# A change to a kernel

A Trainium2 kernel in raw Bass. Each change is traced through the code before it is run; then its result is given, and at the end why.

## The inputs

From the reference program:

~~~python
D_MODEL = 1024
BATCH = 1
SEQ = 1024
DEPTH = 2
CHUNK = 64
N_META = 16
HEAD_DIM = 64
N_GROUPS = 4
GROUP_W = D_MODEL // N_GROUPS
MIX_W = N_GROUPS * GROUP_W
CONV_K = 3
SWA_HEADS = GROUP_W // HEAD_DIM
SWA_KV_HEADS = SWA_HEADS // 2
SWA_GQA = SWA_HEADS // SWA_KV_HEADS
SWA_WINDOW = 128
SWA_WIN_CHUNKS = SWA_WINDOW // CHUNK
ROPE_THETA = 500000.0
ROPE_DIMS = HEAD_DIM // 4
RET_HEADS = GROUP_W // HEAD_DIM
RET_THETA = 10000.0
RET_EPS = 1e-6
RWKV_HEADS = GROUP_W // HEAD_DIM
DECAY_LORA = 32
A_LORA = 32
V_LORA = 32
G_LORA = 64
RWKV_GN_EPS = 64e-5
D_FF = 256 * round(8 * D_MODEL / 3 / 256)
LN_EPS = 1e-5
ALPHA = (2 * DEPTH) ** 0.25
BETA = (8 * DEPTH) ** -0.25
CONV_P = 3 * GROUP_W
SWA_P = SWA_HEADS * HEAD_DIM + 2 * SWA_KV_HEADS * HEAD_DIM
RET_P = 4 * GROUP_W
RWKV_SIZES = (GROUP_W, GROUP_W, GROUP_W, DECAY_LORA, A_LORA, G_LORA)
RWKV_P = sum(RWKV_SIZES)
IN_SIZES = (CONV_P, SWA_P, RET_P, RWKV_P)
IN_P = sum(IN_SIZES)
~~~

The reference program's inputs, by name, type and shape:

~~~text
x: float32 [1, 1024, 1024]
meta_tokens: float32 [16, 1024]
ln_in_g: float32 [1024]
ln_in_b: float32 [1024]
w_in: float32 [2, 1024, 3200]
conv_w: float32 [2, 3, 256]
swa_sinks: float32 [2, 4]
rwkv_mu: float32 [2, 896]
rwkv_w0: float32 [2, 256]
rwkv_w_up: float32 [2, 32, 256]
rwkv_a0: float32 [2, 256]
rwkv_a_up: float32 [2, 32, 256]
rwkv_g_up: float32 [2, 64, 256]
rwkv_k_k: float32 [2, 256]
rwkv_k_a: float32 [2, 256]
rwkv_r_k: float32 [2, 4, 64]
rwkv_gn_w: float32 [2, 256]
rwkv_gn_b: float32 [2, 256]
rwkv_v0: float32 [1, 256]
rwkv_v_down: float32 [1, 256, 32]
rwkv_v_up: float32 [1, 32, 256]
w_out: float32 [2, 1024, 1024]
ln1_g: float32 [2, 1024]
ln1_b: float32 [2, 1024]
ffn_w_up: float32 [2, 1024, 5632]
ffn_conv_w: float32 [2, 3, 5632]
ffn_w_down: float32 [2, 2816, 1024]
ln2_g: float32 [2, 1024]
ln2_b: float32 [2, 1024]
~~~

## The kernel

This version passes the check below. Parts that the changes do not touch are left out, as marked.

~~~python
from contextlib import ExitStack
import concourse.bass as bass
import numpy as np
from concourse import mybir
F32 = mybir.dt.float32
ALU = mybir.AluOpType
ACT = mybir.ActivationFunctionType
AX = mybir.AxisListType
DEPTH, D, META, SEQ = 2, 1024, 16, 1024
TOK = META + SEQ
P = 128
KD = D // P
D_FF = 2816
KF = D_FF // P
NUP = 2 * KF
# ... lines 16 to 20 left out
SLOTS = 5
CHUNKS = [(0, META + 2 * P)] + [(META + 2 * P * c, 2 * P) for c in range(1, 4)]
NCH = len(CHUNKS)
CW = CHUNKS[0][1]
NU = DEPTH * NCH
NT = 1 + SEQ // P
TILES = [(0, META)] + [(META + P * j, P) for j in range(SEQ // P)]
def layer_of(u):
    return u // NCH
def chunk_of(u):
    return CHUNKS[u % NCH]
def span_of(u, ph):
# ... lines 33 to 38 stand in the diff
    return span_of(u, 1)[1] if name[:2] == "dn" else chunk_of(u)[1]
def tiles_of(u):
    c = u % NCH
# ... lines 42 to 48 left out
IN_TILES = ["lo", "r0", "r1", "k0", "k1", "v0", "v1", "cc0", "cx0", "cb0", "cc1", "cx1", "cb1",
            "rq0", "rq1", "rk0", "rk1", "rv0", "rv1", "rg0", "rg1", "sq0", "sq1", "sk", "sv"]
N_IN = len(IN_TILES)
# ... lines 52 to 82 left out
RWKV_START, INPUT_START, SIDE_START, ATTENTION_START = 12, 14, 20, 31
def all_blocks():
    out = [(0, name) for name in in_order(0)] + [(1, name) for name in RET_PART]
# ... lines 86 to 96 stand in the diff
WARM = 22
LAST_VAR = 12
DOWN_ENDS = {(KF * m + KF - 1) // KD: m for m in range(KD)}
BLOCKS = all_blocks()
AT = {key: i for i, key in enumerate(BLOCKS)}
assert len(AT) == len(BLOCKS)
# ... lines 103 to 105 left out
FREED = []
_n = [0, 0]
for _u, _name in BLOCKS:
    _n[by_vector(_name)] += 1
    FREED.append(_n[by_vector(_name)])
def all_uses():
    out = []
    for u, name in BLOCKS:
        l = layer_of(u)
        if name in IN_TILES:
            out.append((l, IN_TILES.index(name), u, name, None))
# ... lines 117 to 123 stand in the diff
USES = all_uses()
LEVELS = 5
def levels_of(j):
    return 3 if j == 0 else LEVELS
def groups_of(u):
    tiles = tiles_of(u)
    return [tiles[:1], tiles[1:]] if u % NCH == 0 else [tiles]
# ... lines 131 to 136 left out
C_AT = {}
# ... lines 138 to 140 left out
P_SIZES = dict(mu=7, w0=2, a0=2, v0=2, k_k=2, k_a=2, r_k=2, gn_w=2, gn_b=2, conv=6, ffn=3 * NUP, sink=4,
               up=256, vdown=64, vup=256, ln1=2 * KD, ln2=2 * KD)
P_AT = {}
for _c, _s in P_SIZES.items():
    P_AT[_c] = sum(P_SIZES[m] for m in P_AT)
NP_COLS = sum(P_SIZES.values())
ROW = {name: i for i, name in enumerate(
# ... lines 148 to 156 left out
    for _ in main:
# ... lines 158 to 162 left out
def rest(*sides):
    live = list(sides)
    while live:
        live = [side for side in live if next(side, "ended") != "ended"]
def advance(program, steps):
    for _ in range(steps):
# ... lines 169 to 173 left out
    for _ in range(ATTENTION_START - SIDE_START - 11 if u == 0 else 0):
        yield
def late(steps, program):
    for _ in range(steps):
        yield
    yield from program
def build(nc, x, meta, weights, params, ln_in, ln_rows, consts, tables, out):
    with ExitStack() as ctx:
        def sb(name, cols):
            return ctx.enter_context(nc.sbuf_tensor(name, [P, cols], F32))
        hT = sb("hT", KD * TOK)[:, :].rearrange("p (k t) -> p k t", k=KD)
        vfirst = sb("vfirst", 2 * TOK)[:, :].rearrange("p (k t) -> p k t", k=2)
        slots = sb("slots", SLOTS * 1024)[:, :].rearrange("p (s w) -> p s w", s=SLOTS)
        rows = sb("rows", NROW * (CW + 2))[:, :].rearrange("p (r t) -> p r t", r=NROW)
        last7 = sb("last7", 14)[:, :].rearrange("p (b r) -> p b r", b=2)
        kbuf = sb("kbuf", 2 * WIN)[:, :].rearrange("p (b s) -> p b s", b=2)
        vbuf = sb("vbuf", 2 * WIN)[:, :].rearrange("p (b s) -> p b s", b=2)
        Vw = sb("Vw", 4 * P)[:, :].rearrange("p (b m k) -> p b m k", b=2, m=2)
# ... lines 192 to 198 stand in the diff
        scr = sb("scr", 3 * CW)
        sqb = scr[:, :].rearrange("p (b t) -> p b t", b=3)
        sqsum, rstdT, meanT = sb("sqsum", CW), sb("rstdT", CW), sb("meanT", CW)
        wset = sb("wset", 5632)
        Zb = sb("Zb", 256)[:, :].rearrange("p (b t k) -> p b t k", b=2, t=2)
        YW = sb("YW", 768)
# ... lines 205 to 214 left out
        S1 = wset[:, 2048:3072].rearrange("p (i h m s) -> p i h m s", i=2, h=4, m=2)
# ... lines 216 to 219 left out
        S2 = [t.rearrange("p (h m s) -> p h m s", h=4, m=2) for t in (wset[:, 4608:5120], scr[:, 0:512])]
# ... lines 221 to 247 left out
        eps_ln, eps_ret, eps_gn = (con[:, C_AT["eps"] + i:C_AT["eps"] + i + 1] for i in range(3))
        psum = ctx.enter_context(nc.psum_tensor("psum", [P, 8, 512], F32))
# ... lines 250 to 255 stand in the diff
            return small[:, at[0] - n:at[0]]
        bn3, mv3, sd3, rstd3 = ([small_cols(n) for _ in range(3)] for n in (12, 2, 1, 1))
        PCp = small_cols(36).rearrange("p (t c) -> p t c", t=2)
        ws1, ws2, ws3 = (small_cols(12) for _ in range(3))
        bn_end, mv_end = small_cols(96).rearrange("p (i s) -> p i s", i=2), small_cols(4).rearrange("p (i s) -> p i s", i=2)
        sd_end, rstd_end, warm = small_cols(2), small_cols(2), small_cols(1)
        mx, nm, rsum, es, den, rden, sk4 = (small_cols(4) for _ in range(7))
        def sem(name):
            return ctx.enter_context(nc.semaphore(name))
# ... lines 265 to 270 stand in the diff
            "w_y", "w_yc", "w_cent", "w_sq", "w_ssq", "w_sd", "w_norm", "w_yT", "w_yTc", "w_mix",
            "r_tr", "r_kc", "r_vc", "r_sc", "r_sm", "r_state", "r_o", "r_oc", "r_ssq", "r_sd", "r_mix",
            "a_kept", "a_window", "a_vt", "a_vtc", "a_sc", "a_scm", "a_max", "a_exp", "a_es", "a_pn", "a_pt", "a_ptc",
# ... lines 274 to 276 left out
        s_slot = [sem(f"slot{i}_loaded") for i in range(SLOTS)]
# ... lines 278 to 284 left out
        def load_input(j, eng):
            src = x[0, P * (j - 1):P * j, :] if j else meta
            eng.dma_start(input_rows(j), src.rearrange("s (k d) -> s k d", k=KD)).then_inc(s_x[j], 16)
# ... lines 288 to 295 left out
        def part(l, h):
# ... lines 297 to 312 left out
        def _(sp):
            def turn_retention(u):
                n, r = chunk_of(u)[1], ROW["rq0"]
                sp.wait_ge(S["r_rope"], 4 * u)
                sp.wait_ge(S["evA"], FREED[AT[u, "rk1"]])
                for dst, src in turned(raw[:, 0:4, 0:n], rows[:, r:r + 4, 2:2 + n]):
                    sp.dma_start(dst, src).then_inc(S["r_turn"], 16)
            def turn_attention(u):
                n, r, t = chunk_of(u)[1], ROW["sq0"], TEMP["tq0"]
                sp.wait_ge(S["smallV"], SMALL_FREED[u, "bo1"])
                sp.wait_ge(S["evA"], FREED[AT[u, "sq1"]])
                for dst, src in turned(gT[:, t:t + 2, 0:n], rows[:, r:r + 2, 2:2 + n]):
                    sp.dma_start(dst, src).then_inc(S["a_turn"], 16)
            def turn_key(u):
                n = chunk_of(u)[1]
                sp.wait_ge(S["evA"], FREED[AT[u, "sk"]])
                for dst, src in turned(temp("tk", n), temp("sk", n)):
                    sp.dma_start(dst, src).then_inc(S["k_turn"], 16)
            first = C_AT["first_end"]
            load_input(1, sp)
            sp.dma_start(con[:, :first], consts[:, :first]).then_inc(S["in_ident"], 16)
            load_input(0, sp)
            load_input(2, sp)
            sp.dma_start(ln_in_sb[:, :], ln_in).then_inc(S["in_first"], 16)
            for i, (l, which, u, name, q) in enumerate(USES):
                if i >= SLOTS:
                    _, _, u0, name0, q0 = USES[i - SLOTS]
                    if q0 is None or q0 in (10, 21):
                        sp.wait_ge(S["blk"], AT[u0, name0] + 1)
                    else:
                        sp.wait_ge(S["down_k"], 20 * u0 + q0 + (0 if q0 > 10 else 1))
                    if name0 == "rk1":
                        turn_retention(u0)
                    if name0 == "sq1":
# ... lines 347 to 353 stand in the diff
                    sp.dma_start(con[:, first:], consts[:, first:]).then_inc(S["in_con"], 16)
                if name == ("rg1" if u == 1 else "lo"):
                    t0, n = chunk_of(u)
                    if u:
                        sp.wait_ge(S["a_rope"], 3 * u)
                        sp.wait_ge(S["r_rope"], 4 * u)
# ... lines 360 to 366 stand in the diff
                    sp.dma_start(par[:, NP_COLS:], params[1]).then_inc(S["in_par"], 16)
        @block.gpsimd
        def _(g):
# ... lines 370 to 375 left out
            def rwkv(u):
                for gi, group in enumerate(groups_of(u)):
# ... lines 378 to 383 left out
                    g.tensor_tensor(S1g, S1g, unit, ALU.add).then_inc(S["w_unit"], 1)
# ... lines 385 to 388 left out
                    g.tensor_tensor(TTg[:, :, 0], TTg[:, :, 0], unit, ALU.add).then_inc(S["w_pool"], 1)
            def store(u):
                for i, (uu, j, off) in enumerate(last_tiles()):
                    if uu == u:
                        if u == NU - 1:
                            g.wait_ge(S["end_tile"], j - NT + 3)
                        else:
# ... lines 396 to 405 stand in the diff
            for b in range(2):
                g.wait_ge(s_out[b], 16 * (len(last_tiles()) // 2))
        @block.scalar
        def _(a):
            act = a.activation
            def evac(u, name, dst, func=ACT.Copy, bias=None, parts=P):
                i, n = AT[u, name], width(u, name)
                a.wait_ge(S["blk"], i + 1)
                kw = {} if bias is None else dict(bias=bias[:parts])
                act(dst[:parts], psum[:parts, i % 2, :n], func, **kw).then_inc(S["evA"], 1)
            def input_tile(j):
                t0, n = TILES[j]
# ... lines 418 to 430 left out
            def ln_squares(i):
                t0, n = span_of(i // 2, i % 2)
                for m in range(KD):
                    a.wait_ge(S["ln_cent"], KD * nth_norm(i) + m + 1)
                    if m >= 3:
                        a.wait_ge(S["ln_sqs"], 7 * nth_norm(i) + max(m - 3, 1))
                    act(sqb[:, m % 3, :n], hT[:, m, t0:t0 + n], ACT.Square).then_inc(S["ln_sq"], 1)
                    yield
            def ln_root(i):
                n = span_of(i // 2, i % 2)[1]
                a.wait_ge(S["n_var"], nth_norm(i) + 1)
                act(rstdT[:, :n], bank(VAR_BANK)[:, :n], ACT.Sqrt, bias=eps_ln).then_inc(S["n_var_out"], 1)
            def ln_affine(i):
                u, ph = divmod(i, 2)
                t0, n = span_of(u, ph)
                gb = pcs(u, "ln2" if ph else "ln1")
                for m in range(KD):
                    a.wait_ge(S["ln_norm"], KD * nth_norm(i) + m + 1)
                    act(hT[:, m, t0:t0 + n], hT[:, m, t0:t0 + n], ACT.Identity, bias=gb[:, KD + m:KD + m + 1],
                        scale=gb[:, m:m + 1]).then_inc(S["ln_hT"], 1)
            def small(u, name, dst, func=ACT.Copy, bias=None, parts=P):
# ... lines 452 to 454 left out
                act(dst[:parts], psum[:parts, SMALL_BANK[name], :n], func, **kw).then_inc(S["smallA"], 1)
            def project(u):
                n, l = chunk_of(u)[1], layer_of(u)
                squares = ln_squares(2 * (u - 1)) if u else iter(())
                def feature(name):
                    i = AT[u, name]
                    a.wait_ge(S["blk"], i + 1)
                    act(last7[:, u % 2, MIXED.index(name):MIXED.index(name) + 1], psum[:, i % 2, n - 1:n], ACT.Copy)
                    act(row(name, n), psum[:, i % 2, :n], ACT.Copy).then_inc(S["evA"], 1)
# ... lines 464 to 513 left out
            def values(u):
                n = chunk_of(u)[1]
                i, first = AT[u, "sv"], n - 2 * P
# ... lines 517 to 528 left out
            def copy_parts(l, dst, col):
                src = psum[:, R0:R0 + 2, col:col + 256]
# ... lines 531 to 538 left out
            def rwkv(u):
                for gi, group in enumerate(groups_of(u)):
# ... lines 541 to 544 left out
                    if ng == 2:
                        for i in range(2):
                            src = psum[:, R0 + 2 * i:R0 + 2 * i + 2, :]
# ... lines 548 to 550 left out
                        for i in range(2):
                            src = psum[:, R0 + 2 * i:R0 + 2 * i + 2, :]
# ... lines 553 to 632 left out
            def side(u):
                tiles = tiles_of(u)
                before, n = tiles_before(u), chunk_of(u)[1]
                for i, (j, off, n_) in enumerate(tiles):
# ... lines 637 to 644 left out
                    act(mixT[:, 4:6, off:off + n_], o, ACT.Copy).then_inc(S["r_oc"], 1)
                    yield
                a.wait_ge(S["r_ssq"], u + 1)
                act(rsd[:, :, :n], psum[:, BX:BX + 2, :n], ACT.Sqrt, bias=eps_ret, scale=1.0 / HD).then_inc(S["r_sd"], 1)
# ... lines 649 to 654 left out
                act(Vw[:WIN - P, :, 1], vt[:WIN - P, :, 1], ACT.Copy).then_inc(S["a_vtc"], 1)
                yield
                for i, (j, off, n_) in enumerate(tiles):
# ... lines 658 to 674 left out
                    act(mixT[:, 2:4, off:off + n_], bank(BX)[:, 0:2 * n_].rearrange("p (g s) -> p g s", g=2),
                        ACT.Copy).then_inc(S["a_mix"], 1)
                    yield
            def finish_tiles(u):
                for i, (uu, j, off) in enumerate(last_tiles()):
                    if uu == u:
# ... lines 681 to 683 left out
                        act(obuf[:, i % 2, 0:512], bank(BX), ACT.Copy).then_inc(S["end_a"], 1)
                        yield
                        yield
            def ffn(u):
                n = span_of(u, 0)[1]
                if u + 1 < NU:
                    a.wait_ge(S["r_rope"], 4 * (u + 1) + 4)
# ... lines 691 to 696 stand in the diff
                        a.wait_ge(S["fconv"], NUP * u + f - 3)
                    act(buf[:, 0:2], last2[:, (u - 1) % 2, f, :] if u % NCH else c("zero"), ACT.Copy)
                    a.wait_ge(S["blk"], i + 1)
                    act(last2[:, u % 2, f, :], psum[:, i % 2, n - 2:n], ACT.Copy)
                    act(buf[:, 2:2 + n], psum[:, i % 2, :n], ACT.Copy).then_inc(S["evA"], 1)
# ... lines 702 to 744 left out
        def _(pe):
            mm = pe.matmul
            used = [0]
            def next_slot():
                i = used[0]
                used[0] += 1
                pe.wait_ge(s_slot[i % SLOTS], 16 * (i // SLOTS + 1))
                return slots[:, i % SLOTS, :]
            def bank_free(i):
                if i >= 2:
                    pe.wait_ge(freed_sem(i - 2), FREED[i - 2])
            def transpose(dst, src, n):
                return pe.transpose(dst, src, ident[:n, :n])
            def feature(u, name, pairs, steps_after=()):
                i, n = AT[u, name], width(u, name)
                bank_free(i)
                for k, (lhsT, rhs) in enumerate(pairs):
                    ins = mm(psum[:, i % 2, :n], lhsT, rhs, start=k == 0, stop=k == len(pairs) - 1)
                    if k in steps_after:
                        yield
                ins.then_inc(S["blk"], 1)
            def dense(u, name, src, steps_after=()):
                w = next_slot()
                yield from feature(u, name, [(w[:, k * P:(k + 1) * P], src[k]) for k in range(KD)], steps_after)
# ... lines 769 to 777 left out
            def h_of(u):
                t0, n = chunk_of(u)
                return [hT[:, k, t0:t0 + n] for k in range(KD)]
            sums = dict(n_mean=0, n_var=0)
# ... lines 782 to 799 left out
            def input_tile(j):
                t0, n = TILES[j]
# ... lines 802 to 816 left out
            def project(u):
                n, h, l = chunk_of(u)[1], h_of(u), layer_of(u)
                a = l * NP_COLS
                up = par[:, a + P_AT["up"]:a + P_AT["up"] + 256]
# ... lines 821 to 866 left out
            def tile_out(u, i, j, n):
# ... lines 868 to 909 left out
                if j:
                    before = layer_of(u) * (NT - 1) + j
# ... lines 912 to 930 left out
            def rwkv(u):
                first = 1 + ROW["lo"]
# ... lines 933 to 935 left out
                for gi, group in enumerate(groups_of(u)):
# ... lines 937 to 961 left out
                    def scores(tag, b, col, off):
                        for ct in range(2):
                            for hh in range(2):
                                for cc, w, cs in chunks_in(n):
                                    a0, pb = 2 + off + HD * cc, HD * hh
                                    dst = bank(b + hh)[:, col:col + 256].rearrange("p (t m s) -> p t m s", t=2, m=2)
# ... lines 968 to 1093 left out
            def side(u):
                tiles = tiles_of(u)
                before, n = tiles_before(u), chunk_of(u)[1]
# ... lines 1097 to 1108 left out
                for i, (j, off, n_) in enumerate(tiles):
# ... lines 1110 to 1133 left out
                    for h in range(4):
                        ins = mm(out_T(h), rVt[:n_, h * HD:(h + 1) * HD], rSM[:n_, h, :n_], start=h < 2, stop=j == 0,
                                 skip_group_check=True)
# ... lines 1137 to 1186 left out
            def finish_tiles(u):
                for i, (uu, j, off) in enumerate(last_tiles()):
                    if uu == u:
                        pe.wait_ge(S["ln_hT"], KD * (nth_norm(2 * u + 1) + 1))
                        pe.wait_ge(S["a_mix"], tiles_before(min(u + 2, NU - 1)) + len(tiles_of(min(u + 2, NU - 1))))
# ... lines 1192 to 1194 left out
                        t0 = TILES[j][0]
# ... lines 1196 to 1201 left out
            def mixer_out(u):
                first = span_of(u, 0)[0] - chunk_of(u)[0]
                n = chunk_of(u)[1]
                nt = len(tiles_of(u))
                pe.wait_ge(S["conv"], 2 * u + 2)
# ... lines 1207 to 1209 left out
                for m in range(KD):
                    rest(dense(u, f"out{m}", [mixT[:, k, first:n] for k in range(KD)]))
                    if 0 < u < NU - 1 and m == 0:
                        ln_mean(2 * u - 1)
                    if 0 < u < NU - 1 and m == 4:
                        ln_var(2 * u - 1)
            def up(u):
# ... lines 1217 to 1225 stand in the diff
                for q in range(KF):
                    w = next_slot()
                    for e in range(KD):
                        m, k = divmod(KD * q + e, KF)
                        i = AT[u, f"dn{m}"]
                        if k == 0:
                            bank_free(i)
                        if m == 0:
                            pe.wait_ge(S["glu"], KF * u + k + 1)
                        ins = mm(psum[:, i % 2, :n], w[:, e * P:(e + 1) * P], gT[:, k, first:first + n], start=k == 0, stop=k == KF - 1)
                        if k == KF - 1:
                            ins.then_inc(S["blk"], 1)
# ... lines 1238 to 1248 left out
            def to_tokens(u, m):
                pe.wait_ge(S["evV"], FREED[AT[u, f"dn{m}"]])
                if m % 4:
                    pe.wait_ge(S["end_stats"], m)
                for i, (j, off, n) in enumerate(tiles_of(u)):
                    t0 = TILES[j][0]
# ... lines 1255 to 1287 left out
        def _(v):
            tt, ts, stt = v.tensor_tensor, v.tensor_scalar, v.scalar_tensor_tensor
            done = [0]
# ... lines 1291 to 1298 left out
            def input_tile(j):
                t0, n = TILES[j]
# ... lines 1301 to 1323 left out
            def residual(u, m, ph):
                t0, n = span_of(u, ph)
                i, inst = AT[u, f"dn{m}" if ph else f"out{m}"], nth_norm(2 * u + ph)
                x, xs = hT[:, m, t0:t0 + n], xsum[:, inst % 2, :n]
                v.wait_ge(S["blk"], i + 1)
                stt(x, x, ALPHA, psum[:, i % 2, :n], ALU.mult, ALU.add).then_inc(S["evV"], 1)
                if m == 0 or (u, ph) == (NU - 1, 1):
                    return
                v.wait_ge(S["evV"], FREED[i])
                if m > 1:
                    v.wait_ge(S["dm_sum"], 7 * inst + m - 1)
                tt(xs, hT[:, 0, t0:t0 + n] if m == 1 else xs, x, ALU.add).then_inc(S["dm_sum"], 1)
            def ln_center(i):
                u, ph = divmod(i, 2)
                inst = nth_norm(i)
                t0, n = span_of(u, ph)
# ... lines 1340 to 1342 left out
                for m in range(KD + 2):
                    if m < KD:
                        x = hT[:, m, t0:t0 + n]
                        tt(x, x, meanT[:, :n], ALU.subtract).then_inc(S["ln_cent"], 1)
                    if m >= 3:
# ... lines 1348 to 1351 left out
                        tt(sqsum[:, :n], sqb[:, 0, :n] if q == 1 else sqsum[:, :n], sqb[:, q % 3, :n],
                           ALU.add).then_inc(S["ln_sqs"], 1)
                    yield
            def ln_normalize(i):
                u, ph = divmod(i, 2)
                inst = nth_norm(i)
                t0, n = span_of(u, ph)
                v.wait_ge(S["n_var_out"], inst + 1)
                v.reciprocal(rstdT[:, :n], rstdT[:, :n]).then_inc(S["ln_rstd"], 1)
                v.wait_ge(S["ln_cent"], KD * (inst + 1))
                v.wait_ge(S["ln_rstd"], inst + 1)
# ... lines 1363 to 1371 stand in the diff
                if c0:
                    v.memset(rows[:, 0:7, 1], 0.0).then_inc(S["halo7"], 1)
# ... lines 1374 to 1376 left out
                def mix(name):
# ... lines 1378 to 1385 left out
                    stt(row(name, n), d, pc(u, "mu", mu_at[name]), row(name, n), ALU.mult, ALU.add).then_inc(S["mixed"], 1)
# ... lines 1387 to 1393 left out
                def chain_a():
# ... lines 1395 to 1409 left out
                    for ct in range(2):
                        k = step(stt(b_[ct], q_[ct], -1.0, a_[ct], ALU.mult, ALU.mult))
                        v.tensor_tensor_scan(m6[ct], reset, s_[ct], 0.0, ALU.mult, ALU.add).then_inc(S["cum"], 1)
                    after(k)
                    for ct in range(2):
                        stt(a_[ct], r_[ct], pc(u, "r_k", ct), k_[ct], ALU.mult, ALU.mult).then_inc(S["rkp"], 1)
# ... lines 1416 to 1431 left out
                def chain_b():
# ... lines 1433 to 1437 left out
                    base = 2 + 4 * (u % NCH)
# ... lines 1439 to 1451 left out
                def rotate_swa(i, x, t):
# ... lines 1453 to 1456 left out
                    tt(x, x, t, ALU.add).then_inc(S["a_rope"], 1)
                turning = rotations(u)
                for i, name in enumerate(input_part(u)):
# ... lines 1460 to 1474 left out
                    if u and name == "rg1":
                        rest(rotations(u))
                    if u == 0 and name in ("rv1", "rg0", "rg1", "sq0"):
                        next(turning, None)
                    if u and i == 12:
# ... lines 1480 to 1485 stand in the diff
                    if name == ("sv" if u else "cx0"):
                        rotate_swa(0, row("sq0", n), temp("tq0", n))
                        rotate_swa(1, row("sq1", n), temp("tq1", n))
# ... lines 1489 to 1502 left out
            def rotations(u):
                n, c0 = chunk_of(u)[1], u % NCH == 0
                first = META if c0 else 0
# ... lines 1506 to 1508 left out
                for i, name in enumerate(["rq0", "rq1", "rk0", "rk1"]):
# ... lines 1510 to 1513 left out
                    tt(x, x, t, ALU.add).then_inc(S["r_rope"], 1)
# ... lines 1515 to 1544 left out
            def project_retention(u):
                conv = chain(short_conv(u - 1, 0), short_conv(u - 1, 1))
# ... lines 1547 to 1552 left out
            def tile_out(u, j, off, n):
# ... lines 1554 to 1562 left out
                before = layer_of(u) * (NT - 1) + j
# ... lines 1564 to 1662 left out
            def side(u):
                tiles = tiles_of(u)
                before, n = tiles_before(u), chunk_of(u)[1]
# ... lines 1666 to 1669 left out
                for i, (j, off, n_) in enumerate(tiles):
# ... lines 1671 to 1680 left out
                    old, new = rS[:, nth % 2], rS[:, (nth + 1) % 2]
# ... lines 1682 to 1703 left out
                for i, (j, off, n_) in enumerate(tiles):
# ... lines 1705 to 1720 left out
                    tt(sk4[:n_], sink[:n_], nm[:n_], ALU.add).then_inc(S["a_max"], 1)
# ... lines 1722 to 1759 left out
            def up(u):
                n = span_of(u, 0)[1]
# ... lines 1762 to 1777 stand in the diff
                glu(KF - 1)
            def down(u):
                for q in range(KF):
                    if u == NU - 1 and q - 1 in DOWN_ENDS:
                        token_stats(DOWN_ENDS[q - 1])
                    if q in DOWN_ENDS:
                        residual(u, DOWN_ENDS[q], 1)
                    if u == NU - 2 and q in DOWN_ENDS and DOWN_ENDS[q] == 0:
# ... lines 1786 to 1791 stand in the diff
                for i in range(2):
                    ins = v.bn_stats(bn_end[:, i, 6 * m:6 * m + 6], end_bank(i, m))
                ins.then_inc(S["end_stats"], 1)
            def last_norms(u):
                yield
                yield from ln_center(2 * u + 1)
# ... lines 1798 to 1805 left out
            def norm_by_tokens():
# ... lines 1807 to 1811 left out
                for i in range(2):
                    v.wait_ge(s_out[i], 16 * (len(last_tiles()) // 2 - 1))
                    v.wait_ge(S["end_mv"], i + 1)
                    stt(obuf[:, i, :], psum[:, R0 + 2 * i:R0 + 2 * i + 2, :].rearrange("p b s -> p (b s)"), mv_end[:, i, 0:1],
                        mix_flat[:, 0:D], ALU.subtract, ALU.mult).then_inc(S["end_cent"], 1)
# ... lines 1817 to 1821 left out
                    stt(obuf[:, i, :], obuf[:, i, :], rstd_end[:, i:i + 1], mix_flat[:, D:2 * D],
                        ALU.mult, ALU.add).then_inc(S["end_tile"], 1)
# ... lines 1824 to 1897 left out
def lay_out(i):
# ... lines 1899 to 1904 left out
    for n, name in enumerate(IN_TILES):
# ... lines 1906 to 1912 left out
        w[:, n] = t.reshape(DEPTH, KD, P, P).transpose(0, 2, 1, 3).reshape(DEPTH, P, 1024)
    chan = np.arange(D)
    for g in range(2):
# ... lines 1916 to 1921 stand in the diff
    p = np.zeros((DEPTH, P, NP_COLS), np.float32)
    def put(name, v):
        p[:, :v.shape[1], P_AT[name]:P_AT[name] + v.shape[2]] = v
    def cols(v):
        return v.reshape(DEPTH, -1, P).transpose(0, 2, 1)
# ... lines 1927 to 1941 left out
    ln_in = np.concatenate([a["ln_in_g"].reshape(KD, P).T, a["ln_in_b"].reshape(KD, P).T], 1)
    ln_rows = np.broadcast_to(np.concatenate([a["ln2_g"][-1], a["ln2_b"][-1]])[None, :], (P, 2 * D))
    con, tables = constants()
    return dict(x=a["x"], meta=a["meta_tokens"], weights=w, params=p, ln_in=ln_in, ln_rows=ln_rows, consts=con, tables=tables)
# ... lines 1946 to 1952 stand in the diff
    build(nc, *args, out)
    r = run_bass_kernel_spmd(nc, [arrays], core_ids=[0])
    return r.results[0]["out_0"]
~~~

## The check

Each version is built for the chip and then run in the instruction-level simulator with its race detector on. The run must end, and the outputs must be finite and agree with the reference within bounds. A version can fail by a data race, a semaphore race, a deadlock, NaN or inf, wrong values, a read of memory that it has not written, or a refusal by the build. The simulator fills memory that was never written with NaN and refuses most reads of bytes that still belong to an earlier tile.

## Change 1, to the kernel above

~~~diff
--- before.py
+++ after.py
@@ -33,6 +33,15 @@
     t0, n = chunk_of(u)
     skip = (META if ph else META - 2) if u == NCH else 0
     return t0 + skip, n - skip
+def seven(u):
+    return u % NCH != 0
+GROUPS = NUP // 4
+FAST = [u for u in range(NU) if seven(u)]
+STEPS7 = ["A11", "S1", "S2", "S4", "S3", "A12", "A22"]
+SUMS = ["S1", "S3", "S2", "S4"]
+SUM_PARTS = [(0, 4), (4, 8), (8, GROUPS)]
+def up_names(u):
+    return [f"us{g}_{s}" for g in range(GROUPS) for s in range(7)] if seven(u) else [f"up{f}" for f in range(NUP)]
 def width(u, name):
     if name[:3] == "out" or name[:2] == "up":
         return span_of(u, 0)[1]
@@ -86,11 +95,11 @@
     for u in range(NU - 1):
         out += [(u, f"out{m}") for m in range(KD)]
         out += [(u + 1, name) for name in in_order(u + 1)]
-        out += [(u, f"up{f}") for f in range(NUP)]
+        out += [(u, name) for name in up_names(u)]
         if u == NU - 2:
             out += [(u + 1, f"out{m}") for m in range(KD)]
         out += [(u, f"dn{m}") for m in range(KD)]
-    out += [(NU - 1, f"up{f}") for f in range(NUP)]
+    out += [(NU - 1, name) for name in up_names(NU - 1)]
     return out + [(NU - 1, f"dn{m}") for m in range(KD)]
 def nth_norm(i):
     return {2 * NU - 3: 2 * NU - 2, 2 * NU - 2: 2 * NU - 3}.get(i, i)
@@ -117,7 +126,16 @@
         elif name[:3] == "out":
             out.append((l, N_IN + int(name[3:]), u, name, None))
         elif name[:2] == "up":
-            out.append((l, N_IN + KD + int(name[2:]), u, name, None))
+            f = int(name[2:])
+            if f % 2 == 0:
+                out += [(l, N_IN + KD + f + half, u, f"up{f + 1}", None) for half in range(2)]
+        elif name[:2] == "us":
+            g, s = map(int, name[2:].split("_"))
+            kind = STEPS7[s]
+            if kind[0] == "A":
+                out.append((l, N_IN + KD + 4 * g + {"A11": 0, "A12": 1, "A22": 3}[kind], u, name, None))
+            else:
+                out.append((l, (g, SUMS.index(kind)), u, name, None))
         elif name == "dn0":
             out += [(l, N_IN + KD + NUP + q, u, f"dn{(8 * q + 7) // KF}", q) for q in range(KF)]
     return out
@@ -192,7 +210,10 @@
         mix_flat = sb("mixT", KD * CW)
         mixT = mix_flat[:, :].rearrange("p (k t) -> p k t", k=KD)
         gT = sb("gT", KF * CW)[:, :].rearrange("p (k t) -> p k t", k=KF)
-        raw = sb("raw", 4 * (CW + 2))[:, :].rearrange("p (r t) -> p r t", r=4)
+        raw = sb("raw", 8 * (CW + 2))[:, :].rearrange("p (r t) -> p r t", r=8)
+        tsum = sb("tsum", 2048)[:, :].rearrange("p (j k t) -> p j k t", j=4, k=4)
+        part2 = sb("part2", 768)[:, :].rearrange("p (j m t) -> p j m t", j=3, m=2)
+        wsum = nc.dram_tensor("wsum", (DEPTH, GROUPS, 4, P, 1024), F32, kind="Internal").ap()
         tmpG = sb("tmpG", 2 * CW)[:, :].rearrange("p (b t) -> p b t", b=2)
         last2 = sb("last2", 4 * NUP)[:, :].rearrange("p (b f t) -> p b f t", b=2, f=NUP)
         xsum = sb("xsum", 2 * CW)[:, :].rearrange("p (b t) -> p b t", b=2)
@@ -250,6 +271,8 @@
         def bank(b):
             return psum[:, b, :]
         R0, R1, R2, R3, BX, BY = 2, 3, 4, 5, 6, 7
+        def product_at(base, s):
+            return bank((base + s) % 2)[:, 0:2 * P]
         at = [0]
         def small_cols(n):
             at[0] += n
@@ -265,6 +288,7 @@
         S = {name: sem(name) for name in (
             "blk", "evA", "evV", "small", "smallA", "smallV", "down_k", "mixed", "halo7", "lo_act", "kx", "ksq", "rkp", "cum", "dexp",
             "conv", "vec", "r_turn", "a_turn", "k_turn", "r_rope", "r_qd", "a_rope", "fconv", "g_silu", "glu",
+            "ws_copy", "ws_first", "ws_second", "ws_third", "tsum", "cadd",
             "dm_sum", "n_mean", "n_mean_out", "n_var", "n_var_out", "ln_cent", "ln_sq", "ln_sqs", "ln_rstd", "ln_norm", "ln_hT",
             "w_tr", "w_trc", "w_s1", "w_s2", "w_mask1", "w_mask2", "w_t0", "w_unit", "w_pool", "w_y1", "w_y1m", "w_tt",
             "w_ttc", "w_lkv", "w_lkvc", "w_au", "w_auc", "w_get", "w_gt1", "w_gts", "w_ets", "w_fc", "w_z", "w_znew",
@@ -347,7 +371,16 @@
                         turn_attention(u0)
                     if name0 == "sk":
                         turn_key(u0)
-                sp.dma_start(slots[:, i % SLOTS, :], weights[l, which]).then_inc(s_slot[i % SLOTS], 16)
+                if name[:2] == "us":
+                    if name == "us0_1" and u == l * NCH + 1:
+                        done = 16 * len(SUM_PARTS) * (l + 1)
+                        sp.wait_ge(S["ws_first"], 2 * done)
+                        sp.wait_ge(S["ws_second"], done)
+                        sp.wait_ge(S["ws_third"], done)
+                    source = weights[l, which] if STEPS7[int(name[-1])][0] == "A" else wsum[l, which[0], which[1]]
+                else:
+                    source = weights[l, which]
+                sp.dma_start(slots[:, i % SLOTS, :], source).then_inc(s_slot[i % SLOTS], 16)
                 if i == 1:
                     sp.dma_start(par[:, 0:NP_COLS], params[0]).then_inc(S["in_par"], 16)
                 if i == 2:
@@ -360,7 +393,7 @@
                     sp.dma_start(tab[:, :, 0:n], tables[:, :, t0:t0 + n]).then_inc(S["tab_loaded"], 16)
                 if 5 < i < 5 + NT - 2:
                     load_input(i - 3, sp)
-                if name == "up0" and u == NU - 1:
+                if name == "us0_0" and u == NU - 1:
                     sp.wait_ge(S["blk"], AT[NU - 1, "out7"] + 1)
                     sp.dma_start(mix_flat[:, 0:2 * D], ln_rows).then_inc(S["end_rows"], 16)
                 if i == 30:
@@ -396,10 +429,37 @@
                             g.wait_ge(S["end_a"], i + 1)
                             g.wait_ge(S["end_v"], i + 1)
                         g.dma_start(out[0, P * (j - 1):P * j, :], obuf[:, i % 2, :]).then_inc(s_out[i % 2], 16)
+            def block_of(l, kind, part):
+                g0, g1 = part
+                if kind[0] == "A":
+                    a = N_IN + KD + {"A11": 0, "A12": 1, "A21": 2, "A22": 3}[kind]
+                    return weights[l, a + 4 * g0:a + 4 * (g1 - 1) + 1:4].rearrange("g p w -> p g w")
+                return wsum[l, g0:g1, SUMS.index(kind)].rearrange("g p w -> p g w")
+            def copy_blocks(l):
+                for part in SUM_PARTS:
+                    for kind, first in (("S1", "A21"), ("S3", "A11"), ("S2", "A11"), ("S4", "A12")):
+                        g.dma_start(block_of(l, kind, part), block_of(l, first, part)).then_inc(S["ws_copy"], 16)
+            def sum_blocks(l):
+                n = len(SUM_PARTS)
+                g.wait_ge(S["ws_copy"], 16 * 4 * n * (l + 1))
+                for part in SUM_PARTS:
+                    for kind, more in (("S1", "A22"), ("S3", "A21")):
+                        g.dma_start(block_of(l, kind, part), block_of(l, more, part), accum_op=ALU.add).then_inc(S["ws_first"], 16)
+                g.wait_ge(S["ws_first"], 16 * 2 * n * (l + 1))
+                for part in SUM_PARTS:
+                    g.dma_start(block_of(l, "S2", part), block_of(l, "S1", part), accum_op=ALU.add).then_inc(S["ws_second"], 16)
+                g.wait_ge(S["ws_second"], 16 * n * (l + 1))
+                for part in SUM_PARTS:
+                    g.dma_start(block_of(l, "S4", part), block_of(l, "S2", part), accum_op=ALU.add).then_inc(S["ws_third"], 16)
             rwkv(0)
+            copy_blocks(0)
+            sum_blocks(0)
             for u in range(NU):
                 if u + 1 < NU:
                     rwkv(u + 1)
+                if u == 0:
+                    copy_blocks(1)
+                    sum_blocks(1)
                 if u - 1 >= NU - NCH:
                     store(u - 1)
             store(NU - 1)
@@ -691,6 +751,30 @@
                 def silu(m):
                     a.wait_ge(S["fconv"], NUP * u + 2 * m + 2)
                     act(tmpG[:, m % 2, :n], tmpG[:, m % 2, :n], ACT.Silu).then_inc(S["g_silu"], 1)
+                if seven(u):
+                    for g in range(GROUPS):
+                        base, nth, r0 = AT[u, f"us{g}_0"], FAST.index(u) * GROUPS + g, 4 * (g % 2)
+                        one, two = raw[:, r0:r0 + 2, :], raw[:, r0 + 2:r0 + 4, :]
+                        a.wait_ge(S["fconv"], NUP * u + max(4 * g - 4, 0))
+                        act(raw[:, r0:r0 + 4, 0:2], last2[:, (u - 1) % 2, 4 * g:4 * g + 4, :], ACT.Copy)
+                        dst = [one[:, :, 2:2 + P], two[:, :, 2 + P:2 + 2 * P], one[:, :, 2 + P:2 + 2 * P],
+                               part2[:, 0], part2[:, 1], part2[:, 2], two[:, :, 2:2 + P]]
+                        for s in range(7):
+                            a.wait_ge(S["blk"], base + s + 1)
+                            if 3 <= s < 6 and nth:
+                                a.wait_ge(S["cadd"], 3 * (nth - 1) + s - 2)
+                            src = product_at(base, s).rearrange("p (m t) -> p m t", m=2)
+                            if s in (1, 6):
+                                act(dst[s], src, ACT.Identity, scale=-1.0).then_inc(S["evA"], 1)
+                            else:
+                                act(dst[s], src, ACT.Copy).then_inc(S["evA"], 1)
+                            if g and s in (2, 4):
+                                silu(2 * g - 2 + (s == 4))
+                            if s in (1, 3, 5, 6):
+                                yield
+                    silu(KF - 2)
+                    silu(KF - 1)
+                    return
                 for f in range(NUP):
                     i, buf = AT[u, f"up{f}"], raw[:, f % 4, :]
                     if NUP * u + f >= 4:
@@ -1217,9 +1301,34 @@
                 t0, n = span_of(u, 0)
                 h = [hT[:, k, t0:t0 + n] for k in range(KD)]
                 pe.wait_ge(S["ln_hT"], KD * (nth_norm(2 * u) + 1))
-                for f in range(NUP):
-                    rest(dense(u, f"up{f}", h))
-                    yield
+                if seven(u):
+                    yield from up_by_seven(u, h)
+                    return
+                for f in range(0, NUP, 2):
+                    w = [next_slot(), next_slot()]
+                    for e in range(2):
+                        rest(feature(u, f"up{f + e}", [(w[k // 4][:, 512 * e + k % 4 * P:512 * e + (k % 4 + 1) * P], h[k])
+                                                       for k in range(KD)]))
+                        yield
+            def up_by_seven(u, h):
+                old, new = [x[:, 0:P] for x in h], [x[:, P:2 * P] for x in h]
+                t1, t3, t2, t4 = ([tsum[:, j, k, :] for k in range(4)] for j in range(4))
+                moving = [old[:4], t1, t2, new[4:], t3, old[4:], t4]
+                for g in range(GROUPS):
+                    base = AT[u, f"us{g}_0"]
+                    for s in range(7):
+                        w = next_slot()
+                        bank_free(base + s)
+                        if g == 0 and s == 1:
+                            pe.wait_ge(S["tsum"], 4 * (FAST.index(u) + 1))
+                        dst = product_at(base, s)
+                        for e in range(2):
+                            for k in range(4):
+                                ins = mm(dst[:, e * P:(e + 1) * P], w[:, (4 * e + k) * P:(4 * e + k + 1) * P], moving[s][k],
+                                         start=s in (0, 1, 5) and e == 0 and k == 0, stop=k == 3, skip_group_check=True)
+                        ins.then_inc(S["blk"], 1)
+                        if s in (1, 3, 5, 6):
+                            yield
             def down(u):
                 n = span_of(u, 1)[1]
                 first = span_of(u, 0)[1] - n
@@ -1363,9 +1472,28 @@
                 for m in range(KD):
                     x = hT[:, m, t0:t0 + n]
                     tt(x, x, rstdT[:, :n], ALU.mult).then_inc(S["ln_norm"], 1)
+            def token_sums(u):
+                t0 = span_of(u, 0)[0]
+                before = 4 * FAST.index(u)
+                b11, b12 = hT[:, 0:4, t0:t0 + P], hT[:, 0:4, t0 + P:t0 + 2 * P]
+                b21, b22 = hT[:, 4:8, t0:t0 + P], hT[:, 4:8, t0 + P:t0 + 2 * P]
+                v.wait_ge(S["ln_hT"], KD * (nth_norm(2 * u) + 1))
+                if before:
+                    v.wait_ge(S["blk"], AT[FAST[FAST.index(u) - 1], f"us{GROUPS - 1}_6"] + 1)
+                tt(tsum[:, 0], b11, b12, ALU.subtract).then_inc(S["tsum"], 1)
+                yield
+                tt(tsum[:, 1], b22, b12, ALU.subtract).then_inc(S["tsum"], 1)
+                yield
+                v.wait_ge(S["tsum"], before + 2)
+                stt(tsum[:, 2], tsum[:, 1], -1.0, b11, ALU.mult, ALU.subtract).then_inc(S["tsum"], 1)
+                yield
+                v.wait_ge(S["tsum"], before + 3)
+                stt(tsum[:, 3], tsum[:, 2], -1.0, b21, ALU.mult, ALU.subtract).then_inc(S["tsum"], 1)
+                yield
             def project(u):
                 t0, n = chunk_of(u)
                 l, c0 = layer_of(u), u % NCH == 0
+                sums = token_sums(u - 1) if u and seven(u - 1) else iter(())
                 mu_at = {name: i for i, name in enumerate(["r0", "r1", "k0", "k1", "v0", "v1", "lo"])}
                 center = ln_center(2 * (u - 1)) if u else iter(())
                 first = META if c0 else 0
@@ -1480,6 +1608,8 @@
                         ln_normalize(2 * (u - 1))
                     if u and name in ("cb0", "cb1"):
                         rest(short_conv(u, int(name[2])))
+                    if i >= 18:
+                        next(sums, None)
                     if name == "sq0":
                         v.tensor_copy(kbuf[:, 0, META:KPAD], kbuf[:, 1, WIN - HD:])
                         v.tensor_copy(vbuf[:, 0, META:KPAD], vbuf[:, 1, WIN - HD:]).then_inc(S["a_kept"], 1)
@@ -1762,16 +1892,51 @@
                 def glu(m):
                     v.wait_ge(S["g_silu"], KF * u + m + 1)
                     tt(gT[:, m, :n], gT[:, m, :n], tmpG[:, m % 2, :n], ALU.mult).then_inc(S["glu"], 1)
-                for f in range(NUP):
+                def conv(f, src):
                     m, s = divmod(f, 2)
-                    src, w = raw[:, f % 4, :], layer_of(u) * NP_COLS + P_AT["ffn"] + 3 * f
+                    w = layer_of(u) * NP_COLS + P_AT["ffn"] + 3 * f
                     y = tmpG[:, m % 2, :n] if s else gT[:, m, :n]
-                    v.wait_ge(S["evA"], FREED[AT[u, f"up{f}"]])
                     k = step(ts(y, src[:, 2:2 + n], par[:, w + 2:w + 3], None, ALU.mult))
                     after(k)
                     k = step(stt(y, src[:, 1:1 + n], par[:, w + 1:w + 2], y, ALU.mult, ALU.add))
                     after(k)
                     stt(y, src[:, 0:n], par[:, w:w + 1], y, ALU.mult, ALU.add).then_inc(S["fconv"], 1)
+                if seven(u):
+                    for g in range(GROUPS):
+                        base, nth, r0 = AT[u, f"us{g}_0"], FAST.index(u) * GROUPS + g, 4 * (g % 2)
+                        one, two = raw[:, r0:r0 + 2, :], raw[:, r0 + 2:r0 + 4, :]
+                        for s in range(7):
+                            if g and s < 3:
+                                for f in ((4 * g - 4, 4 * g - 3), (4 * g - 2,), (4 * g - 1,))[s]:
+                                    conv(f, raw[:, 4 * ((g - 1) % 2) + f % 4, :])
+                            if s == 3:
+                                v.wait_ge(S["evA"], FREED[base + 3])
+                                tt(one[:, :, 2 + P:2 + 2 * P], one[:, :, 2 + P:2 + 2 * P], part2[:, 0], ALU.add).then_inc(S["cadd"], 1)
+                            if s == 4:
+                                v.wait_ge(S["evA"], FREED[base + 4])
+                                tt(two[:, :, 2 + P:2 + 2 * P], two[:, :, 2 + P:2 + 2 * P], part2[:, 1],
+                                   ALU.subtract).then_inc(S["cadd"], 1)
+                                v.wait_ge(S["cadd"], 3 * nth + 2)
+                                v.tensor_copy(last2[:, u % 2, 4 * g:4 * g + 4, :], raw[:, r0:r0 + 4, 2 * P:2 * P + 2])
+                            if s == 5:
+                                v.wait_ge(S["evA"], FREED[base + 5])
+                                tt(one[:, :, 2:2 + P], one[:, :, 2:2 + P], part2[:, 2], ALU.add).then_inc(S["cadd"], 1)
+                            if g and s in (3, 5):
+                                glu(2 * g - 2 + (s == 5))
+                            if s == 6:
+                                v.wait_ge(S["evA"], FREED[base + 6])
+                                v.wait_ge(S["cadd"], 3 * nth + 3)
+                            if s in (1, 3, 5, 6):
+                                yield
+                    for f in range(NUP - 4, NUP):
+                        conv(f, raw[:, 4 * ((GROUPS - 1) % 2) + f % 4, :])
+                        if f % 2:
+                            glu(f // 2)
+                    return
+                for f in range(NUP):
+                    m, s = divmod(f, 2)
+                    v.wait_ge(S["evA"], FREED[AT[u, f"up{f}"]])
+                    conv(f, raw[:, f % 4, :])
                     if s and m:
                         glu(m - 1)
                     yield
@@ -1786,6 +1951,8 @@
                         rest(ln_center(2 * u + 2))
                     if u == NU - 2 and q in DOWN_ENDS and DOWN_ENDS[q] == 3:
                         ln_normalize(2 * u + 2)
+                    if u == NU - 2 and q in DOWN_ENDS and DOWN_ENDS[q] == 6:
+                        rest(token_sums(u + 1))
                     yield
             def token_stats(m):
                 v.wait_ge(S["end_tok"], m + 1)
@@ -1916,6 +2083,7 @@
         chan[G + g * P:G + (g + 1) * P] = G + (2 * (np.arange(P) // HD) + g) * HD + np.arange(P) % HD
     w[:, N_IN:N_IN + KD] = a["w_out"][:, chan].reshape(DEPTH, KD, P, KD, P).transpose(0, 3, 2, 1, 4).reshape(DEPTH, KD, P, 1024)
     up = a["ffn_w_up"].reshape(DEPTH, KD, P, 2, KF, P).transpose(0, 4, 3, 2, 1, 5)
+    up = up.reshape(DEPTH, GROUPS, 2, 2, P, 2, 4, P).transpose(0, 1, 2, 5, 4, 3, 6, 7)
     w[:, N_IN + KD:N_IN + KD + NUP] = up.reshape(DEPTH, NUP, P, 1024)
     down = a["ffn_w_down"].reshape(DEPTH, KF, P, KD, P).transpose(0, 3, 1, 2, 4).reshape(DEPTH, KF, KD, P, P)
     w[:, N_IN + KD + NUP:] = down.transpose(0, 1, 3, 2, 4).reshape(DEPTH, KF, P, 1024)
@@ -1946,7 +2114,7 @@
 def kernel(**inputs):
     import concourse.bacc as bacc
     from concourse.bass_utils import run_bass_kernel_spmd
-    nc = bacc.Bacc("TRN2", target_bir_lowering=False, num_devices=1)
+    nc = bacc.Bacc("TRN2", target_bir_lowering=False, num_devices=1, dynamic_dma_scratch_size=2048)
     arrays = {f"in_{k}": np.ascontiguousarray(v) for k, v in lay_out(inputs).items()}
     args = [nc.dram_tensor(k, v.shape, F32, kind="ExternalInput").ap() for k, v in arrays.items()]
     out = nc.dram_tensor("out_0", (1, SEQ, D), F32, kind="ExternalOutput").ap()
~~~

### Trace

1. Hunks in order.
   - Helpers: `seven`, `GROUPS=11`, `FAST=[1,2,3,5,6,7]`, and `us{g}_{s}` names in `all_blocks` and `all_uses`.
   - Memory: `raw` goes from 4 to 8 rows; `tsum`, `part2` and DRAM `wsum` are new. `product_at` uses banks 0 and 1.
   - Semaphores `ws_*`, `tsum` and `cadd` are new.
   - SP loads from `wsum` behind waits; `end_rows` is keyed on `us0_0`.
   - Pool builds the sums by DMA copy and accumulate.
   - ACT, PE and DVE get seven-product paths, and DVE gets `token_sums`.
   - The host up layout is reordered, and the DMA scratch becomes 2048.

2. Layout. The new up array is (layer, g, mi, khalf, P, s, k4, P). Block 4g+2mi+khalf holds A(mi,khalf), with s at column 512s. A11, A12, A21, A22 are therefore 0, 1, 2, 3, as the table in `block_of` says. In an ordinary chunk f=2m takes blocks f and f+1 (k halves), and `w[k // 4][:, 512 * e + k % 4 * P...]` picks half k//4 and s=e. Both uses carry the name `up{f+1}`, so each slot is released after its second reader.

3. Algebra. Weights: S1=A21+A22, S3=A11+A21, S2=A11+S1, S4=A12+S2. Tokens: t1=B11-B12, t3=B22-B12, t2=-t3-B11, t4=-t2-B21=B22-B12+B11-B21.
   - Call the products p0 to p6. Expected: C11=p0+p5, C12=p0+p1+p2+p3, C22=-(p0+p1+p2+p4), C21=-(p0+p2+p4+p6).
   - C22 test: A11B11 + (A21+A22)(B11-B12) - (A11+A21+A22)(B22-B12+B11) + (A11+A21)(B22-B12). The A11 terms cancel. A21 leaves -B12 and A22 leaves -B22, so negation gives A21B12+A22B22.
   - C21 replaces p1 by A22·t4. A22 collects -t3-B11+t4=-B21 and A21 collects -B11, which is right after negation.
   - C12: A12·B22, plus (A11+A21+A22)(B22+t2), where B22+t2=B12-B11. With t1=B11-B12 only A11(B12-B11) survives, and adding p0 gives A11B12+A12B22.

4. PSUM. s=0,2,4,6 share one bank and s=1,3,5 the other. Starts fall at s=0, 1, 5, on e=0,k=0 only. The Trainium skill's PSUM page states that a start clears the whole bank's bits and a clear bit overwrites, so the e=1 columns begin clean. The bank holds p0, p0+p2, p0+p2+p4, then adds p6; the other holds p1, p1+p3, then a fresh p5. Can s=2 accumulate while s=0 is being read? `bank_free(base+2)` waits for evacuation of base+0. Group 1 starts at base+7, where the parity flips; its s=0 waits for s=5 and its s=1 for s=6. The freeing semaphore depends on `by_vector`, whose lines are left out.

5. Evacuation. One-old gets p0, two-new -p1, one-new p0+p2, `part2` p1+p3, p0+p2+p4 and p5, and two-old -(p0+p2+p4+p6). DVE adds, subtracts, adds, which matches step 3. All shapes are [P,2,128]. `part2[0]` at nth=1 waits `cadd`≥1, `part2[1]` ≥2 and `part2[2]` ≥3: exactly the previous group's readers.

6. `raw` reuse. Group g writes rows 4(g%2).. after `fconv`≥NUP*u+4g-4, which is the last conv of group g-2. Groups 0 and 1 wait for every earlier chunk. At u=4, f=0 waits NUP*4-3, meaning conv 40 of u=3 is done, and conv 40 was the last conv to read row 0. The rotation DMA into rows 0..3 stays behind the retained `r_rope` and `evA` waits.

7. `last2`. The DVE copy takes columns 256 and 257, tokens 254 and 255, after `cadd`≥3nth+2. It carries no increment. Does ACT at u+1 know of it? ACT waits `fconv`≥NUP*(u+1), raised by later DVE instructions of the strict FIFO that the skill's PSUM page describes. The reader is covered.

8. conv and glu. Group g's DVE runs convs 4g-4..4g-1 at s=0..2, glu(2g-2) at s=3 and glu(2g-1) at s=5. ACT's silu(2g-2) after s=2 needs 4g-2 convs, and silu(2g-1) after s=4 needs 4g. The last four convs follow the s=6 waits, and ACT's last two silus match glu(20) and glu(21). `tmpG` slots are rewritten only after their glu. No cycle appears; each generator yields 44 times, as before.

9. `token_sums`. project(2,3,4,6,7) serves chunks 1,2,3,5,6, and down(6) serves 7. The order equals `FAST`, so PE's `tsum`≥4(index+1) is exact. Old sums are protected by `blk` of the previous fast chunk's `us10_6`. The place of ACT's `ln_affine` calls is left out, so i≥18 cannot be proved free of stalls here; normalization is printed earlier than the sums in `down` as well.

10. `wsum`. Per layer: 12 copies (192), 6 first adds (96), 3 second (48), 3 third (48). Every stage waits for the previous total, and SP waits for all three before `us0_1` of u=1 and u=5. A slot load therefore never reads unfinished sums, if the totals are unambiguous.

11. Can layer 1's third adds meet SP's `ws_third`≥48 for layer 0? Pool's code never waits on `ws_third`. But layer 1's copies are issued after those adds on the same software queue, and Pool waits `ws_copy`≥384 before any layer 1 add. The skill's DMA page says all 16 engines post each software-DMA increment, as a strongly ordered write that lands after every earlier write of that engine. The full copy count therefore implies that the layer 0 third increments have landed. The order rests on that property rather than on a direct wait, so a stricter race detector could object.

12. Space. `raw` +4384 B, `tsum` 8192 and `part2` 3072 make 15648 B. Scratch, if it was the skill's 16 KiB, gives back 14336, a net 1312 B. The full sum cannot be formed. One sum DMA has at most 4×128 rows of 4 KiB, and three parts keep it small against the reduced ring; the Trainium skill does not give that ring's capacity. The new engine operands are legal: Pool touches no PSUM, and the accumulating DMA is issued from Pool.

13. Weighing. Arithmetic, banks, buffers and counts agree. The riskiest new access is SP's load of a layer 0 `S4` block behind `ws_third`, closed by Pool's `g.wait_ge(S["ws_copy"], ...)` with strongly ordered increments. If that is not credited, a semaphore race would be the first failure; space and hidden `ln_affine` placement are lesser risks. The forecast is a pass.

Verdict before the run: it passes the check (chance of passing: 62 in 100).

### Result

The version passed the check. It also gave the right result on a Trainium2 chip.

## Why change 1 passed

A near version failed with a data race:

~~~text
PsumBankConflict: PSUM bank conflict (core 0): Activation READ(psum) and the earlier PE WRITE(psum) both use PSUM bank 1, partitions 0-31, and nothing orders them: the earlier instruction is PE instruction #2582 and engine Activation is only synchronized with PE instructions through #2574.
Prior Instruction I-9723 :  PE Matmult out=[dt.float32@psum_set+896:[[4096, 128], [1, 128]]] in=[dt.float32@tsum_set+384:[[2048, 128], [1, 128]], dt.float32@slots_set+3968:[[5120, 128], [1, 128]]] start_tensor_calc=False stop_tensor_calc=True tile_size=(128, 128) tile_position=(0, 0)  update:S[blk]++1
[cut]
~~~

From that version to this one:

~~~diff
--- before.py
+++ after.py
@@ -273,7 +273,5 @@
         R0, R1, R2, R3, BX, BY = 2, 3, 4, 5, 6, 7
         def product_at(base, s):
-            if s == 5:
-                return bank(1 - base % 2)[:, 0:2 * P]
-            return bank(base % 2)[:, 2 * P:4 * P] if s in (1, 3) else bank(base % 2)[:, 0:2 * P]
+            return bank((base + s) % 2)[:, 0:2 * P]
         at = [0]
         def small_cols(n):
@@ -1328,5 +1326,5 @@
                             for k in range(4):
                                 ins = mm(dst[:, e * P:(e + 1) * P], w[:, (4 * e + k) * P:(4 * e + k + 1) * P], moving[s][k],
-                                         start=s in (0, 5) and e == 0 and k == 0, stop=k == 3, skip_group_check=True)
+                                         start=s in (0, 1, 5) and e == 0 and k == 0, stop=k == 3, skip_group_check=True)
                         ins.then_inc(S["blk"], 1)
                         if s in (1, 3, 5, 6):
~~~

The tightest place is the pair of PSUM banks shared by PE and Activation. `product_at` returns `bank((base + s) % 2)`, so product s lies in the other bank from s-1. `bank_free(base + s)` waits for the evacuation of block base+s-2, the previous user of that same bank. PE can therefore fill one bank while Activation reads the other.

The near version kept s=0 and s=1 in one bank, in different columns, under the same wait. The message shows it. Output offset 896 is bank 1, column 384, and `tsum_set+384` is t1 with k=3. PE #2582 is therefore the last of the eight matmuls of s=1. Activation is synchronized only through #2574, the last matmul of s=0. The read is likely the evacuation of s=0. `bank_free(base + 1)` never waits for that read, and separate columns do not help: the PSUM page says two engines collide per bank and quadrant, whatever the address. That rule decides the case, and the message agrees.

The second differing line follows from the first. With its own bank, s=1 no longer inherits the bits that s=0 cleared, so it needs its own start. s=3 then adds to s=1, and s=5 starts afresh after s=3 has been evacuated.

The trace in hindsight. The forecast was right. Step 4 decided it: even and odd products in separate banks, `bank_free(base+2)` after the read of base+0, and the parity flip at base+7. Step 13 named the `wsum` load as the riskiest access, while the near run failed on the banks that step 4 had closed. The pass settles for this version step 11's doubt about a stricter detector and step 12's unfinished space sum. Step 4 rested on the left-out `by_vector`, step 9 on the left-out `ln_affine` calls, and step 12 on a guessed 16 KiB scratch and an unstated ring capacity.

To carry over. When a change places several matmul products in PSUM while another engine evacuates them, check for each product that the wait before its first matmul covers the last read of the whole bank, not only of its columns. When a product moves to another bank, check again which matmul clears that bank's bits.
